# A change to a kernel

A Trainium2 kernel in raw Bass. Each change is traced through the code before it is run; then its result is given, and at the end why.

## The inputs

From the reference program:

~~~python
D_MODEL = 1024
BATCH = 1
SEQ = 256
DEPTH = 1
CHUNK = 64
EPS = 1e-6
GDN_HEADS = 8
GDN_DK = 128
GDN_DV = 128
GDN_QK = GDN_HEADS * GDN_DK
GDN_V = GDN_HEADS * GDN_DV
CONV_W = 4
RWKV_HEAD = 64
RWKV_WIDTH = D_MODEL
RWKV_HEADS = RWKV_WIDTH // RWKV_HEAD
DECAY_LORA = 64
AAA_LORA = 64
GATE_LORA = 128
RWKV_GN_EPS = 64e-5
GDN_QKV_COLS = 2 * GDN_QK + GDN_V
RWKV_COLS = 3 * RWKV_WIDTH + DECAY_LORA + AAA_LORA + GATE_LORA
IN_WIDTHS = (GDN_QKV_COLS, GDN_V, GDN_HEADS, GDN_HEADS, RWKV_COLS, D_MODEL, D_MODEL)
N_IN_COLS = GDN_QKV_COLS + GDN_V + 2 * GDN_HEADS + RWKV_COLS + 2 * D_MODEL
N_EXPERTS = 32
TOP_K = 4
D_FF = D_MODEL
SWIGLU_ALPHA = 1.702
SWIGLU_LIMIT = 7.0
MOE_BLOCK = 128
kernel_name = "hybrid_gdn_rwkv7_moe_block"
_drawn_inputs = setup_inputs
def setup_inputs(seed: int = 0) -> dict:
    key = jax.random.key(seed)
    ks = jax.random.split(key, 32)
    f32 = jnp.float32
    L, D = DEPTH, D_MODEL
    nrm = lambda k, shape, s: jax.random.normal(k, shape, f32) * s
    dt = jnp.exp(jax.random.uniform(ks[4], (L, GDN_HEADS), f32, math.log(1e-3), math.log(1e-1)))
    w0_base = jnp.linspace(-6.0, -1.0, RWKV_WIDTH, dtype=f32)
    return {
        "x": nrm(ks[0], (BATCH, SEQ, D), 1.0),
        "norm_mix": 1.0 + nrm(ks[1], (L, D), 0.1),
        "w_in": nrm(ks[2], (L, D, N_IN_COLS), D ** -0.5),
        "gdn_conv": nrm(ks[3], (L, CONV_W, GDN_QKV_COLS), CONV_W ** -0.5),
        "gdn_A_log": jnp.log(jax.random.uniform(ks[5], (L, GDN_HEADS), f32, 1.0, 16.0)),
        "gdn_dt_bias": dt + jnp.log(-jnp.expm1(-dt)),
        "gdn_norm": 1.0 + nrm(ks[6], (L, GDN_DV), 0.1),
        "rwkv_mu": jax.random.uniform(ks[7], (L, RWKV_COLS), f32),
        "rwkv_w0": w0_base + nrm(ks[8], (L, RWKV_WIDTH), 0.1),
        "rwkv_w2": nrm(ks[9], (L, DECAY_LORA, RWKV_WIDTH), 0.1),
        "rwkv_a0": nrm(ks[10], (L, RWKV_WIDTH), 0.1),
        "rwkv_a2": nrm(ks[11], (L, AAA_LORA, RWKV_WIDTH), AAA_LORA ** -0.5),
        "rwkv_g2": nrm(ks[12], (L, GATE_LORA, RWKV_WIDTH), GATE_LORA ** -0.5),
        "rwkv_k_k": 0.85 + nrm(ks[13], (L, RWKV_WIDTH), 0.05),
        "rwkv_k_a": 1.0 + nrm(ks[14], (L, RWKV_WIDTH), 0.05),
        "rwkv_r_k": nrm(ks[15], (L, RWKV_HEADS, RWKV_HEAD), 0.1),
        "rwkv_ln_w": 1.0 + nrm(ks[16], (L, RWKV_WIDTH), 0.1),
        "rwkv_ln_b": nrm(ks[17], (L, RWKV_WIDTH), 0.02),
        "proj_a": nrm(ks[18], (L, GDN_V, D), GDN_V ** -0.5),
        "proj_b": nrm(ks[19], (L, RWKV_WIDTH, D), RWKV_WIDTH ** -0.5),
        "w_out": nrm(ks[20], (L, D, D), D ** -0.5),
        "norm_ffn": 1.0 + nrm(ks[21], (L, D), 0.1),
        "router_w": nrm(ks[22], (L, D, N_EXPERTS), D ** -0.5),
        "router_b": nrm(ks[23], (L, N_EXPERTS), 0.01),
        "w_gate_up": nrm(ks[24], (L, N_EXPERTS, D, 2 * D_FF), D ** -0.5),
        "b_gate_up": nrm(ks[25], (L, N_EXPERTS, 2 * D_FF), 0.02),
        "w_down": nrm(ks[26], (L, N_EXPERTS, D_FF, D), D_FF ** -0.5),
        "b_down": nrm(ks[27], (L, N_EXPERTS, D), 0.02),
        "norm_final": 1.0 + nrm(ks[28], (D,), 0.1),
    }
def setup_inputs(seed=0):
    import zlib
    import numpy as np
    out = dict(_drawn_inputs(seed))
    spreads = {}
    factors = {'b_gate_up': 5.396, 'b_down': 6.261}
    for name, (base, spread) in spreads.items():
        noise = np.random.default_rng([zlib.crc32(name.encode()), seed]).standard_normal(out[name].shape)
        drawn = base * np.exp(spread * noise) if base else spread * noise
        out[name] = __import__('jax').numpy.asarray(drawn.astype(out[name].dtype))
    for name, factor in factors.items():
        out[name] = (out[name] * factor).astype(out[name].dtype)
    return out
~~~

## The kernel

This version passes the check below. Parts that the changes do not touch are left out, as marked.

~~~python
from contextlib import ExitStack
from math import exp
import numpy as np
import concourse.bass as bass
from concourse import mybir
F32 = mybir.dt.float32
F32R = mybir.dt.float32r
I32 = mybir.dt.int32
U32 = mybir.dt.uint32
U8 = mybir.dt.uint8
ALU = mybir.AluOpType
ACT = mybir.ActivationFunctionType
AX = mybir.AxisListType
P = 128
T = 256
NT = T // P
D = 1024
KT = D // P
HEADS = 8
NE = 32
SLOTS = 64
PANEL = 512
EPS = 1e-6
GN_EPS = 64e-5
DECAY = exp(-0.5)
GLU_ALPHA, GLU_LIMIT = 1.702, 7.0
C_Q, C_K, C_V, C_Z, C_B, C_A = 0, 1024, 2048, 3072, 4096, 4104
C_R, C_RK, C_RV, C_LORA, C_GA, C_GB = 4112, 5136, 6160, 7184, 7440, 8464
K_ID, K_ONE, K_BLK, K_INC, K_STR, K_M4, K_SEL, K_IOTA, K_COL, K_UNI, K_DUO = 0, 128, 256, 384, 512, 640, 1152, 2176, 2304, 2320, 2336
K_N = 2368
LEVELS = 7
ROWS_A = 8 + 4 * 24
PB = 128
(P_MU, P_A0, P_KK, P_KA, P_RK, P_LNW, P_LNB, P_NF, P_GN) = (PB + r for r in (0, 26, 34, 42, 50, 58, 66, 74, 82))
ROWS_B = 83
# ... lines 36 to 59 left out
        low = ((t[:, None] // (2 * b)) == (t[None] // (2 * b))) & ((t[:, None] // b) % 2 == 1) & ((t[None] // b) % 2 == 0)
        m[:, lv, 0], m[:, lv, 1] = low, low.T
    return c, m.reshape(P, -1)
def hybrid_block(nc, A, slots=SLOTS):
    ctx = ExitStack()
    with ctx:
        def sb(name, shape, dt=F32):
            return ctx.enter_context(nc.sbuf_tensor(name, shape, dt))
        def both_types(name, shape):
            with nc.sbuf_tensor(name + "_r", shape, F32R) as rounded:
                pass
            return sb(name, shape), rounded
        sems = {}
        def S(name):
            if name not in sems:
                sems[name] = ctx.enter_context(nc.semaphore(name))
            return sems[name]
# ... lines 77 to 86 left out
        scr, scr_r = both_types("scr", [P, 6 * 2048])
        arena, arena_r = both_types("arena", [P, 11 * 2048])
        passes = sb("passes", [1, 1], I32)
        ps = ctx.enter_context(nc.psum_tensor("ps", [P, 8, 512], F32))
        rows = scr[0:8, 10240:10240 + 6 * T].rearrange("p (w t) -> p w t", w=6)
        R = [arena[:, 2048 * r:2048 * (r + 1)] for r in range(11)]
        W3 = [r.rearrange("p (m t) -> p m t", m=8) for r in R]
        W4 = [r.rearrange("p (c m t) -> p c m t", c=2, m=8) for r in R]
        def C(k, n=P, rows_=P):
            return cst[0:rows_, k:k + n]
        ident, ones, blk = C(K_ID), C(K_ONE), C(K_BLK)
        incl, strict = C(K_INC), C(K_STR)
        def col(j):
            return cst[:, K_COL + j:K_COL + j + 1]
        def uni(h):
            return cst[:, K_UNI + 7 - h:K_UNI + 15 - h]
        def duo(m):
            return cst[:, K_DUO + 14 - 2 * m:K_DUO + 30 - 2 * m]
        def spread(m, duos=False):
            return cst[64:80, K_SEL + P * m:K_SEL + P * (m + 1)] if duos else cst[0:8, K_SEL + P * m:K_SEL + P * (m + 1)]
        def cols8(j, n=T, k=8):
            return par[:, j:j + k].unsqueeze(2).broadcast_to([P, k, n])
        panel = [ring[:, s * 4096:(s + 1) * 4096].rearrange("p (k c) -> p k c", k=KT) for s in range(3)]
        hT = W3[0]
        high = [scr_r[:, 2048 * n:2048 * (n + 1)].rearrange("p (k c) -> p k c", k=KT) for n in range(3)]
        hTh, hTl = (scr_r[:, 6144 + 2048 * n:8192 + 2048 * n].rearrange("p (k t) -> p k t", k=KT) for n in range(2))
        high2 = [arena_r[:, 2048 * r:2048 * (r + 1)].rearrange("p (k c) -> p k c", k=KT) for r in (1, 2, 9)]
        yah, yal, ybh, ybl, mgh, mgl = (arena_r[:, 2048 * r:2048 * (r + 1)].rearrange("p (k t) -> p k t", k=KT) for r in (4, 5, 3, 10, 8, 6))
        panel_r = [ring_r[:, s * 4096:(s + 1) * 4096].rearrange("p (k c) -> p k c", k=KT) for s in range(3)]
        KQ = arena[:, 2048:6144].rearrange("p (h c w t) -> p h c w t", h=8, c=2, w=2)
        AR = arena[:, 2048:6144].rearrange("p (m c w t) -> p m c w t", m=8, c=2, w=2)
        BK = arena[:, 6144:10240].rearrange("p (m c w t) -> p m c w t", m=8, c=2, w=2)
        MM = scr[:, 0:8192].rearrange("p (u w t) -> p u w t", u=16, w=4)
        TI = scr[:, 8192:10240].rearrange("p (u t) -> p u t", u=16)
        TI2 = scr[:, 8192:10240]
        GN2 = scr[0:8, 0:512]
        ON = R[1][0:8, 0:T]
        RN, RV = R[1][64:80, 0:T], R[0][64:80, 0:T]
        QDt = R[4][:, 0:1024]
        TT = scr[:, 10240:12288].rearrange("p (u t) -> p u t", u=16)
# ... lines 127 to 129 left out
        LS = ring[:, 4096:8192]
# ... lines 131 to 136 left out
        w_proj = [A[n].rearrange("l (k p) c -> p (l k) c", p=P) for n in ("proj_a", "proj_b", "w_out")]
# ... lines 138 to 164 left out
        def gu_slot(s):
            return ring[:, s * 2048:(s + 1) * 2048] if s < 6 else scr[:, (s - 6) * 2048:(s - 5) * 2048]
        def dn_slot(s):
            return scr[:, (s + 2) * 2048:(s + 3) * 2048].rearrange("p (k c) -> p k c", k=2)
        def projected(n):
            return n if n <= 8 else 2 * n - 8
        block = ctx.enter_context(nc.Block())
        first = [C_Q, C_K, C_V, C_Z, C_R, C_RK, C_RV, C_GA, C_GB]
        MM0 = 4
        HB = 6
        @block.sync
        def _(sp):
            def load(dst, src, sem):
                sp.dma_start(dst, src).then_inc(S(sem), 16)
# ... lines 179 to 202 left out
            def gate_up(it, e, s):
                sp.wait_ge(S("gu_used"), 8 * it + (s + 1))
                load(gu_slot(s), w_gu[:, bass.ds(8 * e + s, 1), :].rearrange("p k c -> p (k c)"), f"gu_in{s}")
            def down(it, e, s):
                sp.wait_ge(S("dn_used"), 4 * it + (s + 1))
                load(dn_slot(s), w_dn[:, bass.ds(8 * e + 2 * s, 2), :], f"dn_in{s}")
            def biases(it, e):
                sp.wait_ge(S("brow_used"), it + 1)
                for n in range(2):
                    load(brow[n], b_gu[bass.ds(e, 1), 1024 * n:1024 * (n + 1)], "brow_in")
            for q in range(6):
                sp.wait_ge(*[(S("mm_ready"), MM0 + 36), (S("mm_ready"), MM0 + 38), (S("gg_ready"), 4),
                             (S("pj_ready"), 2), (S("pj_ready"), 4), (S("pj_ready"), 6)][q])
                load(panel[(20 + q) % 3], w_proj[q // 2][:, :, PANEL * (q % 2):PANEL * (q % 2 + 1)], f"panel_in{(20 + q) % 3}")
                if q == 1:
                    sp.wait_ge(S("rot_ready"), 2)
                    for s in (6, 7):
                        gate_up(0, 0, s)
                    for s in range(4):
                        down(0, 0, s)
            sp.wait_ge(S("pj_ready"), 8)
            load(rt_w, A["router_w"].rearrange("l (k p) e -> p (l k) e", p=P), "rt_in")
            load(rt_b, A["router_b"], "rt_in")
            load(bdn, A["b_down"].rearrange("l e c -> (l e) c"), "bdn_in")
            load(nfb, A["norm_final"].rearrange("(a d) -> a d", a=1).partition_broadcast(P).rearrange("p a d -> p (a d)"), "nf_in")
            biases(0, 0)
            for s, before in ((4, 8), (5, 8), (0, 12), (1, 12), (2, 16), (3, 16)):
                sp.wait_ge(S("pj_ready"), before)
                gate_up(0, 0, s)
            def expert(it, e):
                for s in range(8):
                    gate_up(it, e, s)
                biases(it, e)
                for s in range(4):
                    down(it, e, s)
# ... lines 238 to 249 left out
        def _(pe):
# ... lines 251 to 324 left out
            def inverse(v):
                WS = R[9] if v else R[0]
# ... lines 327 to 418 left out
            SG = R[0].rearrange("p (c d) -> p c d", c=2)
# ... lines 420 to 432 left out
            for m in range(8):
                ins = mm(ps[:, (3, 6, 7, 2)[m // 2], T * (m % 2):T * (m % 2 + 1)], spread(m, True), RN, start=True, stop=True)
                if m % 2:
                    ins.then_inc(S("norm_spread"), 1)
            pe.wait_ge(S("norm_used"), 16)
            pe.wait_ge(S("rrk_ready"), 1)
            for q in range(4):
                mm(ps[:, (2, 3, 6, 7)[q], :], blk, SQ[:, 512 * q:512 * (q + 1)], start=True, stop=True).then_inc(S("rbn_ready"), 1)
            V = R[0].rearrange("p (c d) -> p c d", c=2)
            for hf in range(2):
                pe.wait_ge(S("prep_done"), hf + 1)
                if hf:
                    pe.wait_ge(S("rot_read"), 1)
                for u in range(16):
                    m, p, c = 4 * hf + u // 4, (u // 2) % 2, u % 2
                    q = slice(64 * p, 64 * p + 64)
                    b = (0, 1, 4, 5)[u % 4]
# ... lines 450 to 466 left out
                YS, KB = R[9][:, 0:512], R[9][:, 1024:2048]
                SS = R[9][:, 512:768]
                U0, U1 = scr[:, 8192:8704], scr[:, 8704:9216]
                for h in range(8):
                    ins = mm(ps[:, 0, 64 * h:64 * h + 64], MM[:, 2 * h, 2, :], vh(0, h), start=True, stop=True)
                ins.then_inc(S("ry_ready"), 1)
                for w in range(2):
                    for m in range(4):
                        ins = tr(ps[:, 2 + w, P * m:P * (m + 1)], BK[:, 4 * hf + m, 0, w, :], ident)
                ins.then_inc(S("rkb_ready"), 1)
                pe.wait_ge(S("ry_copied"), 2 * hf + 1)
                for h in range(8):
                    ins = mm(ps[:, 1, 64 * h:64 * h + 64], TT[:, 2 * h, :], YS[:, 64 * h:64 * h + 64], start=True, stop=True)
                ins.then_inc(S("ru_ready"), 1)
                pe.wait_ge(S("ru_copied"), 2 * hf + 1)
                pe.wait_ge(S("rkb_copied"), hf + 1)
                for h in range(8):
                    m, p = h // 2, h % 2
                    out = ps[64 * p:64 * p + 64, 4, 64 * m:64 * m + 64]
                    mm(out, KB[:, 512 + P * m + 64 * p:512 + P * m + 64 * p + 64], vh(0, h), start=True, stop=False)
                    ins = mm(out, KB[:, P * m + 64 * p:P * m + 64 * p + 64], U0[:, 64 * h:64 * h + 64], start=False, stop=True)
                ins.then_inc(S("rs_ready"), 1)
                pe.wait_ge(S("rs_copied"), hf + 1)
                for h in range(8):
                    m, p = h // 2, h % 2
                    q = slice(64 * p, 64 * p + 64)
                    out = ps[:, 5 + 2 * p, 64 * m:64 * m + 64]
                    mm(out, AR[q, 4 * hf + m, 1, 0, :], SS[q, 64 * m:64 * m + 64], start=True, stop=False)
                    ins = mm(out, MM[:, 2 * h + 1, 2, :], vh(1, h), start=False, stop=True)
                ins.then_inc(S("ry_ready"), 1)
                pe.wait_ge(S("ry_copied"), 2 * hf + 2)
                for h in range(8):
                    ins = mm(ps[:, 6, 64 * h:64 * h + 64], TT[:, 2 * h + 1, :], YS[:, 64 * h:64 * h + 64], start=True, stop=True)
                ins.then_inc(S("ru_ready"), 1)
                pe.wait_ge(S("ru_copied"), 2 * hf + 2)
                for h in range(8):
                    m, p = h // 2, h % 2
                    q = slice(64 * p, 64 * p + 64)
# ... lines 505 to 509 left out
                    ins = mm(o1, SS[q, 64 * m:64 * m + 64], AR[q, 4 * hf + m, 1, 1, :], start=False, stop=True)
                ins.then_inc(S("rot_ready"), 1)
            pe.wait_ge(S("rot_read"), 2)
            for q in range(4):
                mm(ps[:, 4 + q, :], blk, R[10][:, 512 * q:512 * (q + 1)], start=True, stop=True).then_inc(S("rmu_ready"), 1)
            pe.wait_ge(S("rmu_read"), 4)
            for m in range(8):
                ins = mm(ps[:, 4 + m // 2, T * (m % 2):T * (m % 2 + 1)], LS[:, 1024 + P * m:1024 + P * (m + 1)], lora[:, 1, :], start=True, stop=True)
                if m % 2:
                    ins.then_inc(S("gg_ready"), 1)
            def branch(u, yh, yl):
                pe.wait_ge(S("low_ready"), 36 + u + 1)
                for f in range(2):
                    for k in range(KT):
                        out = ps[:, u, T * f:T * (f + 1)]
                        c0 = P * (2 * (u % 2) + f)
                        wh, wl = high2[u % 3][:, k, P * f:P * (f + 1)], panel_r[(20 + u // 2) % 3][:, k, c0:c0 + P]
                        mm(out, wh, yh[:, k, :], start=k == 0, stop=False)
                        mm(out, wh, yl[:, k, :], start=False, stop=False)
                        ins = mm(out, wl, yh[:, k, :], start=False, stop=k == KT - 1)
                ins.then_inc(S("pj_ready"), 1)
            pe.wait_ge(S("input_low"), 2)
            branch(0, yah, yal)
            pe.wait_ge(S("gg_read"), 4)
            for m in range(8):
                pe.wait_ge(S("rvs_ready"), m // 2 + 1)
                ins = mm(ps[64:80, 4, 0:T], duo(m), R[0][:, T * m:T * (m + 1)], start=m == 0, stop=m == 7)
            ins.then_inc(S("norm_sums"), 1)
            branch(1, yah, yal)
            pe.wait_ge(S("norm_inverse"), 4)
            for m in range(8):
                ins = mm(ps[:, 4 + m // 2, T * (m % 2):T * (m % 2 + 1)], spread(m, True), RV, start=True, stop=True)
                if m % 2:
                    ins.then_inc(S("norm_spread"), 1)
            branch(2, yah, yal)
            branch(3, yah, yal)
            pe.wait_ge(S("yb_low"), 1)
            for u in range(4, 8):
                branch(u, ybh, ybl)
            for n in range(2):
                for half in range(2):
                    hp = 8 + 2 * n + half
                    pe.wait_ge(S("low_ready"), 36 + hp + 1)
                    for c in range(NT):
                        for k in range(KT):
                            if hp == 8 and c == 0 and k % 2 == 0:
                                pe.wait_ge(S("merged_low"), k // 2 + 1)
                            out, w = ps[:, 2 * n + c, T * half:T * (half + 1)], slice(P * c, P * (c + 1))
                            wh, wl = high2[hp % 3][:, k, :], panel_r[(24 + n) % 3][:, k, T * half:T * (half + 1)]
                            mm(out, mgh[:, k, w], wh, start=k == 0, stop=False)
                            mm(out, mgh[:, k, w], wl, start=False, stop=False)
                            ins = mm(out, mgl[:, k, w], wh, start=False, stop=k == KT - 1)
                        ins.then_inc(S("pj_ready"), 1)
            pe.wait_ge(S("h2_ready"), 1)
            for k in range(KT):
# ... lines 565 to 585 left out
            def gated_bias(bank):
                c, n = bank // 2, bank % 2
                mm(ps[:, bank, :], gT[:, P * c:P * (c + 1)], bdn[:, 512 * n:512 * (n + 1)], start=True, stop=False, skip_group_check=True)
            def scatter(par_, banks=range(4), last=False):
                for bank in banks:
                    c, n = bank // 2, bank % 2
                    ins = mm(ps[:, bank, :], PgT[:, par_, c, :], ysb[:, par_, 512 * n:512 * (n + 1)], start=False, stop=last, skip_group_check=True)
                return ins
            def gather(half):
                for k in range(4):
                    for c in range(NT):
                        kk = 4 * half + k
                        ins = mm(ps[:, 7, P * k:P * (k + 1)], H2[:, c, P * kk:P * (kk + 1)], Psel[:, c, :], start=c == 0, stop=c == NT - 1)
                ins.then_inc(S("xg_ready"), 1)
            def expert(it, pair, par_, q):
                pe.wait_ge(S("xg_copied"), it + 2 - q)
                for k in range(KT):
                    if q == 0 and k == 2:
                        for c in range(NT):
                            ins = tr(ps[:, 7, P * c:P * (c + 1)], Pgat[:, c, :], ident)
                        ins.then_inc(S("pt_ready"), 1)
                    pe.wait_ge(S(f"gu_in{k}"), 16 * it + 16)
                    for n in range(4):
                        s = slice(64 * (n % 2), 64 * (n % 2) + 64)
                        ins = mm(ps[s, 4 + n // 2, :], xgT[:, par_, k, 64 * q:64 * q + 64], gu_slot(k)[:, 512 * n:512 * (n + 1)],
                                 start=k == 0, stop=False, skip_group_check=True)
                    ins.then_inc(S("gu_used"), 1)
                pe.wait_ge(S("brow_in"), 32 * it + 32)
                for n in range(4):
                    s = slice(64 * (n % 2), 64 * (n % 2) + 64)
                    ins = mm(ps[s, 4 + n // 2, :], cst[0:1, K_ONE:K_ONE + 64], brow[n // 2][:, 512 * (n % 2):512 * (n % 2 + 1)],
                             start=False, stop=True, skip_group_check=True)
                ins.then_inc(S("brow_used"), 1)
                pe.wait_ge(S("sel_made"), pair + 2)
                pe.wait_ge(S("pt_copied") if q == 0 else S("xg_copied"), pair + 1 if q == 0 else it + 2)
                gather(q)
                pe.wait_ge(S("y_copied"), it + 1)
                scatter(1 - par_, (2 * q,))
                pe.wait_ge(S("h_ready"), it + 1)
                for j in range(4):
                    ins = tr(ps[:, 6, P * j:P * (j + 1)], act_h[:, P * j:P * (j + 1)], ident)
                ins.then_inc(S("at_ready"), 1)
                scatter(1 - par_, (2 * q + 1,))
                pe.wait_ge(S("at_copied"), it + 1)
                for kk in range(KT):
                    b, half, sub = kk // 4, (kk // 2) % 2, kk % 2
                    if kk % 2 == 0:
                        pe.wait_ge(S(f"dn_in{kk // 2}"), 16 * it + 16)
                    for n in range(2):
                        ins = mm(ps[64 * n:64 * n + 64, 6, :], actT[:, 2 * b + sub, 64 * half:64 * half + 64],
                                 dn_slot(kk // 2)[:, kk % 2, 512 * n:512 * (n + 1)], start=kk == 0, stop=kk == KT - 1, skip_group_check=True)
                    if kk % 2:
                        ins.then_inc(S("dn_used"), 1)
# ... lines 639 to 656 left out
        def _(act):
# ... lines 658 to 668 left out
            def take_high(i, u):
                j, half = u // 2, u % 2
                if half == 0:
                    act.wait_ge(S(f"panel_in{(1 + j) % 3}"), 48 * i + 16 * (j // 3 + (3 if (1 + j) % 3 == 0 else 1)))
                act.wait_ge(S("mm_ready"), 18 * i + (MM0 + u))
                af(high[u % 3], panel[(1 + j) % 3][:, :, 256 * half:256 * half + 256], ACT.Copy).then_inc(S("high_ready"), 1)
# ... lines 675 to 742 left out
            for h in range(HEADS):
                o = 1024 * (h % 2)
                DM, EG = TI2[:, o:o + 256], TI2[:, o + 768:o + 896]
# ... lines 746 to 748 left out
            def inverse(v):
                WS = R[9] if v else R[0]
# ... lines 751 to 763 left out
            U = scr[:, 8192:10240]
# ... lines 765 to 795 left out
            for hf in range(2):
# ... lines 797 to 801 left out
                for c in range(NT):
# ... lines 803 to 808 left out
                            ins = af(pair[:, :, w, :], ps[:, 5 + 2 * w, 0:256].rearrange("p (m v) -> p m v", m=4), ACT.Copy)
                        ins.then_inc(S("ry_copied"), 1)
                    act.wait_ge(S("ru_ready"), 2 * hf + c + 1)
                    af(scr[:, 8192 + 512 * c:8704 + 512 * c], ps[:, (1, 6)[c], :], ACT.Copy, scale=-1.0).then_inc(S("ru_copied"), 1)
                act.wait_ge(S("rot_ready"), hf + 1)
                af(two(R[10][:, 1024 * hf:1024 * (hf + 1)]), ps[:, 2:4, :], ACT.Copy).then_inc(S("rot_read"), 1)
            def take_high2(hp):
                q, half = hp // 2, hp % 2
                if half == 0:
                    act.wait_ge(S(f"panel_in{(20 + q) % 3}"), 16 * (7, 9, 11, 8, 10, 12)[q])
                if hp >= 3:
                    act.wait_ge(S("pj_ready"), projected(hp - 2))
                af(high2[hp % 3], panel[(20 + q) % 3][:, :, T * half:T * (half + 1)], ACT.Copy).then_inc(S("high_ready"), 1)
            take_high2(0)
            act.wait_ge(S("norm_used"), 12)
            af(yah, W3[5], ACT.Copy).then_inc(S("input_high"), 1)
            for q in range(4):
                act.wait_ge(S("rmu_read"), q + 1)
                af(R[0][:, 512 * q:512 * (q + 1)], R[10][:, 512 * q:512 * (q + 1)], ACT.Square).then_inc(S("rvs_ready"), 1)
            take_high2(1)
            take_high2(2)
            act.wait_ge(S("norm_sums"), 4)
            af(RV, ps[64:80, 4, 0:T], ACT.Sqrt, scale=1.0 / 64, bias=cst[64:80, K_COL + 2:K_COL + 3]).then_inc(S("norm_roots"), 1)
            take_high2(3)
            act.wait_ge(S("yb_ready"), 1)
            af(ybh, W3[10], ACT.Copy).then_inc(S("input_high"), 1)
            for hp in range(4, 8):
                take_high2(hp)
            for q in range(4):
                act.wait_ge(S("merged"), q + 1)
                af(mgh[:, 2 * q:2 * q + 2, :], W3[6][:, 2 * q:2 * q + 2, :], ACT.Copy).then_inc(S("merged_high"), 1)
                if q < 3:
                    take_high2(8 + q)
# ... lines 842 to 852 left out
            def expert(it):
                act.wait_ge(S("glu_ready"), it + 1)
                af(sgm, glu, ACT.Sigmoid, scale=GLU_ALPHA).then_inc(S("sig_ready"), 1)
# ... lines 856 to 867 left out
        def _(dve):
            V = nc.vector
            steps = [0]
            def then(ins):
                steps[0] += 1
                ins.then_inc(S("dve_step"), 1)
                dve.wait_ge(S("dve_step"), steps[0])
            def bc(ap, n, axis=2, shape=None):
                return ap.unsqueeze(axis).broadcast_to(shape)
# ... lines 877 to 952 left out
                V.tensor_tensor(v, v, ps[:, 4 + h % 2, :].rearrange("p (w c t) -> p w c t", w=2, c=2), ALU.mult).then_inc(S("norm_used"), 1)
# ... lines 954 to 959 left out
            def differences(h):
                dve.wait_ge(S("head_ready"), h + 1)
                for c in range(NT):
                    ins = V.tensor_scalar(work(h)[0][:, P * c:P * (c + 1)], ps[:, 2 * (h % 4), P * c:P * (c + 1)], tb[:, 0, c, h:h + 1], 0.0, ALU.subtract, ALU.min)
                ins.then_inc(S("gd_ready"), 1)
            differences(0)
            for h in range(HEADS):
                b = 2 * (h % 4)
                DM, DI, DS, EG = work(h)
# ... lines 969 to 1012 left out
            X = R[0][:, 0:1024]
# ... lines 1014 to 1026 left out
                V.tensor_tensor(o, ps[:, (2, 3, 6, 7)[q], :], o, ALU.mult).then_inc(S("norm_used"), 1)
# ... lines 1028 to 1052 left out
                V.tensor_tensor(o, ps[:, (3, 6, 7, 2)[q], :], o, ALU.mult).then_inc(S("norm_used"), 1)
# ... lines 1054 to 1064 left out
                else:
                    dve.wait_ge(S("rbk_ready"), 1)
                V.tensor_tensor(BK[:, m, :, 0, :], m4(AA)[:, m], En[:, m], ALU.mult).then_inc(S("prep_done"), 1)
            dve.wait_ge(S("prep_done"), 2)
            for hf in range(2):
                for u in range(16):
                    dve.wait_ge(S("rm_ready"), 16 * hf + u + 1)
# ... lines 1072 to 1081 left out
                dve.wait_ge(S("rs_ready"), hf + 1)
                V.tensor_tensor(R[9][:, 512:768].rearrange("p (m v) -> p m v", m=4), ps[:, 4, 0:256].rearrange("p (m v) -> p m v", m=4),
                                dsc[:, 4 * hf:4 * hf + 4].unsqueeze(2).broadcast_to([P, 4, 64]), ALU.mult).then_inc(S("rs_copied"), 1)
            dve.wait_ge(S("rot_read"), 2)
            for q in range(4):
                o = R[10][:, 512 * q:512 * (q + 1)]
                dve.wait_ge(S("rmu_ready"), q + 1)
                V.scalar_tensor_tensor(out=o, in0=ps[:, 4 + q, :], scalar=-1.0 / 64, in1=o, op0=ALU.mult, op1=ALU.add).then_inc(S("rmu_read"), 1)
            dve.wait_ge(S("rmu_read"), 4)
            dve.wait_ge(S("r8_ready"), 1)
# ... lines 1092 to 1097 left out
            dve.wait_ge(S("gg_read"), 4)
            dve.wait_ge(S("norm_roots"), 4)
            V.reciprocal(RV, RV).then_inc(S("norm_inverse"), 1)
            for m in range(8):
                o = R[10][:, T * m:T * (m + 1)]
                dve.wait_ge(S("norm_spread"), m // 2 + 17)
                ins = V.scalar_tensor_tensor(out=o, in0=o, scalar=par[:, P_LNW + m:P_LNW + m + 1], in1=ps[:, 4 + m // 2, T * (m % 2):T * (m % 2 + 1)],
                                             op0=ALU.mult, op1=ALU.mult)
                if m % 2:
                    ins.then_inc(S("norm_used"), 1)
            dve.wait_ge(S("norm_used"), 20)
            V.tensor_tensor(R[10], R[10], R[8], ALU.add).then_inc(S("yb_ready"), 1)
            dve.wait_ge(S("input_high"), 3)
            V.tensor_tensor(ybl, W3[10], ybh.bitcast(F32), ALU.subtract).then_inc(S("yb_low"), 1)
            def merged_low(q):
                dve.wait_ge(S("merged_high"), q + 1)
                k = slice(2 * q, 2 * q + 2)
                V.tensor_tensor(mgl[:, k, :], W3[6][:, k, :], mgh[:, k, :].bitcast(F32), ALU.subtract).then_inc(S("merged_low"), 1)
            for u in range(8):
                q = u % 4
                ga, g = (R[r][:, 512 * q:512 * (q + 1)] for r in (6, 6 + u // 4))
                dve.wait_ge(S("pj_ready"), u + 1)
                then(V.tensor_tensor(g, ps[:, u, :], g, ALU.mult))
                if u >= 4:
                    V.tensor_tensor(ga, ga, g, ALU.add).then_inc(S("merged"), 1)
                if u >= 5:
                    merged_low(q - 1)
            merged_low(3)
            for n in range(2):
                for c in range(NT):
                    dve.wait_ge(S("pj_ready"), 11 + 4 * n + c)
                    o = x[:, c, 512 * n:512 * (n + 1)]
                    V.tensor_tensor(o, ps[:, 2 * n + c, :], o, ALU.add).then_inc(S("x1_ready"), 1)
# ... lines 1131 to 1170 left out
            def choose():
                for q in range(2):
                    for c in range(NT):
                        s = slice(64 * q, 64 * q + 64)
                        V.tensor_scalar(Psel[:, c, s], iot[:, s], cur[:, q, c:c + 1], None, ALU.is_equal)
                        ins = V.tensor_scalar(Pgat[:, c, s], iot[:, s], cur[:, q, c:c + 1], cur[:, q, 2 + c:3 + c], ALU.is_equal, ALU.mult)
                ins.then_inc(S("sel_made"), 1)
# ... lines 1178 to 1193 left out
            def take_tokens(halves_before, par_, half):
                k = slice(4 * half, 4 * half + 4)
                dve.wait_ge(S("xg_ready"), halves_before + 1)
                V.tensor_tensor(xgT[:, par_, k, :], ps[:, 7, :].rearrange("p (k s) -> p k s", k=4), nfeat[:, k, :], ALU.mult).then_inc(S("xg_copied"), 1)
            def expert(it, pair, e, par_, q):
                if q == 0:
                    dve.wait_ge(S("pt_ready"), pair + 1)
                    V.tensor_copy(PgT[:, par_, :, :].rearrange("p c t -> p (c t)"), ps[:, 7, 0:T]).then_inc(S("pt_copied"), 1)
                    V.tensor_copy(cur, tab[:, bass.ds(e + 2, 2), :]).then_inc(S("cur_ready"), 1)
                    dve.wait_ge(S("cur_ready"), pair + 1)
                    choose()
                dve.wait_ge(S("brow_used"), it + 2)
                V.tensor_scalar(v2(glu), fl(0), GLU_LIMIT, None, ALU.min).then_inc(S("glu_ready"), 1)
                V.tensor_scalar(v2(lin), fl(1), GLU_LIMIT, -GLU_LIMIT, ALU.min, ALU.max).then_inc(S("moe_step"), 1)
                dve.wait_ge(S("moe_step"), 2 * it + 1)
                V.scalar_tensor_tensor(out=lin, in0=lin, scalar=1.0, in1=glu, op0=ALU.add, op1=ALU.mult).then_inc(S("moe_step"), 1)
                dve.wait_ge(S("moe_step"), 2 * it + 2)
                dve.wait_ge(S("sig_ready"), it + 1)
                V.tensor_tensor(act_h, lin, sgm, ALU.mult).then_inc(S("h_ready"), 1)
                take_tokens(it + 2, 1 - par_, q)
                dve.wait_ge(S("at_ready"), it + 1)
                V.tensor_copy(actT.rearrange("p c s -> p (c s)"), ps[:, 6, :]).then_inc(S("at_copied"), 1)
                dve.wait_ge(S("dn_used"), 4 * it + 8)
                for n in range(2):
                    ins = V.tensor_copy(ysb[64 * q:64 * q + 64, par_, 512 * n:512 * (n + 1)], ps[64 * n:64 * n + 64, 6, :])
                ins.then_inc(S("y_copied"), 1)
# ... lines 1220 to 1240 left out
        def _(pool):
            G = nc.gpsimd
            pool.wait_ge(S("input_high"), 1)
            G.tensor_tensor(hTl, hT, hTh.bitcast(F32), ALU.subtract).then_inc(S("input_low"), 1)
# ... lines 1245 to 1249 left out
                    G.tensor_tensor(low, w, high[u % 3].bitcast(F32), ALU.subtract).then_inc(S("low_ready"), 1)
# ... lines 1251 to 1263 left out
            G.tensor_copy(TT, eye).then_inc(S("tt_ready"), 1)
            pool.wait_ge(S("rbn_read"), 4)
            G.tensor_tensor(W3[8], W3[8], cols8(P_LNB), ALU.add).then_inc(S("r8_ready"), 1)
            pool.wait_ge(S("rot_ready"), 1)
            G.tensor_copy(TT, eye).then_inc(S("tt_ready"), 1)
            for hp in range(12):
                q, half = hp // 2, hp % 2
                if hp == 1:
                    pool.wait_ge(S("input_high"), 2)
                    G.tensor_tensor(yal, W3[5], yah.bitcast(F32), ALU.subtract).then_inc(S("input_low"), 1)
                pool.wait_ge(S("high_ready"), 36 + hp + 1)
                w, low = (r[(20 + q) % 3][:, :, T * half:T * (half + 1)] for r in (panel, panel_r))
                G.tensor_tensor(low, w, high2[hp % 3].bitcast(F32), ALU.subtract).then_inc(S("low_ready"), 1)
_NAMES = ["x", "norm_mix", "w_in", "gdn_conv", "gdn_A_log", "gdn_dt_bias", "gdn_norm", "rwkv_mu", "rwkv_w0", "rwkv_w2", "rwkv_a0",
          "rwkv_a2", "rwkv_g2", "rwkv_k_k", "rwkv_k_a", "rwkv_r_k", "rwkv_ln_w", "rwkv_ln_b", "proj_a", "proj_b", "w_out", "norm_ffn",
          "router_w", "router_b", "w_gate_up", "b_gate_up", "w_down", "b_down", "norm_final"]
def kernel(**inputs):
# ... lines 1281 to 1290 left out
    for full, a in arrays.items():
        aps[full[3:]] = nc.dram_tensor(full, a.shape, _mybir.dt.from_np(a.dtype), kind="ExternalInput").ap()
    aps["out"] = nc.dram_tensor("out_0", (1, T, D), F32, kind="ExternalOutput").ap()
# ... lines 1294 to 1297 left out
~~~

## The check

Each version is built for the chip and then run in the instruction-level simulator with its race detector on. The run must end, and the outputs must be finite and agree with the reference within bounds. A version can fail by a data race, a semaphore race, a deadlock, NaN or inf, wrong values, a read of memory that it has not written, or a refusal by the build. The simulator fills memory that was never written with NaN and refuses most reads of bytes that still belong to an earlier tile.

## Change 1, to the kernel above

~~~diff
--- before.py
+++ after.py
@@ -111,7 +111,7 @@
         high = [scr_r[:, 2048 * n:2048 * (n + 1)].rearrange("p (k c) -> p k c", k=KT) for n in range(3)]
         hTh, hTl = (scr_r[:, 6144 + 2048 * n:8192 + 2048 * n].rearrange("p (k t) -> p k t", k=KT) for n in range(2))
         high2 = [arena_r[:, 2048 * r:2048 * (r + 1)].rearrange("p (k c) -> p k c", k=KT) for r in (1, 2, 9)]
-        yah, yal, ybh, ybl, mgh, mgl = (arena_r[:, 2048 * r:2048 * (r + 1)].rearrange("p (k t) -> p k t", k=KT) for r in (4, 5, 3, 10, 8, 6))
+        ybh, ybl, mgh, mgl = (arena_r[:, 2048 * r:2048 * (r + 1)].rearrange("p (k t) -> p k t", k=KT) for r in (3, 10, 8, 6))
         panel_r = [ring_r[:, s * 4096:(s + 1) * 4096].rearrange("p (k c) -> p k c", k=KT) for s in range(3)]
         KQ = arena[:, 2048:6144].rearrange("p (h c w t) -> p h c w t", h=8, c=2, w=2)
         AR = arena[:, 2048:6144].rearrange("p (m c w t) -> p m c w t", m=8, c=2, w=2)
@@ -166,6 +166,7 @@
             return ring[:, s * 2048:(s + 1) * 2048] if s < 6 else scr[:, (s - 6) * 2048:(s - 5) * 2048]
         def dn_slot(s):
             return scr[:, (s + 2) * 2048:(s + 3) * 2048].rearrange("p (k c) -> p k c", k=2)
+        late_slot, late_in = (2, 0, 2, 1, 0, 2), (7, 9, 8, 11, 10, 9)
         def projected(n):
             return n if n <= 8 else 2 * n - 8
         block = ctx.enter_context(nc.Block())
@@ -210,23 +211,26 @@
                 sp.wait_ge(S("brow_used"), it + 1)
                 for n in range(2):
                     load(brow[n], b_gu[bass.ds(e, 1), 1024 * n:1024 * (n + 1)], "brow_in")
-            for q in range(6):
-                sp.wait_ge(*[(S("mm_ready"), MM0 + 36), (S("mm_ready"), MM0 + 38), (S("gg_ready"), 4),
-                             (S("pj_ready"), 2), (S("pj_ready"), 4), (S("pj_ready"), 6)][q])
-                load(panel[(20 + q) % 3], w_proj[q // 2][:, :, PANEL * (q % 2):PANEL * (q % 2 + 1)], f"panel_in{(20 + q) % 3}")
-                if q == 1:
-                    sp.wait_ge(S("rot_ready"), 2)
-                    for s in (6, 7):
-                        gate_up(0, 0, s)
-                    for s in range(4):
-                        down(0, 0, s)
+            def late_panel(q):
+                load(panel[late_slot[q]], w_proj[q // 2][:, :, PANEL * (q % 2):PANEL * (q % 2 + 1)], f"panel_in{late_slot[q]}")
+            for q, (sem, count) in enumerate((("mm_ready", MM0 + 36), ("mm_ready", MM0 + 38), ("pj_ready", 2), ("gg_ready", 4))):
+                sp.wait_ge(S(sem), count)
+                late_panel(q)
+            sp.wait_ge(S("rot_ready"), 2)
+            for s in (6, 7):
+                gate_up(0, 0, s)
+            for s in range(4):
+                down(0, 0, s)
+            for q in (4, 5):
+                sp.wait_ge(S("pj_ready"), 2 * q - 4)
+                late_panel(q)
             sp.wait_ge(S("pj_ready"), 8)
             load(rt_w, A["router_w"].rearrange("l (k p) e -> p (l k) e", p=P), "rt_in")
             load(rt_b, A["router_b"], "rt_in")
             load(bdn, A["b_down"].rearrange("l e c -> (l e) c"), "bdn_in")
             load(nfb, A["norm_final"].rearrange("(a d) -> a d", a=1).partition_broadcast(P).rearrange("p a d -> p (a d)"), "nf_in")
             biases(0, 0)
-            for s, before in ((4, 8), (5, 8), (0, 12), (1, 12), (2, 16), (3, 16)):
+            for s, before in ((2, 8), (3, 8), (0, 12), (1, 12), (4, 16), (5, 16)):
                 sp.wait_ge(S("pj_ready"), before)
                 gate_up(0, 0, s)
             def expert(it, e):
@@ -438,6 +442,13 @@
             pe.wait_ge(S("rrk_ready"), 1)
             for q in range(4):
                 mm(ps[:, (2, 3, 6, 7)[q], :], blk, SQ[:, 512 * q:512 * (q + 1)], start=True, stop=True).then_inc(S("rbn_ready"), 1)
+            def piece(u, bank, n):
+                f = n // 2
+                for k in range(4 * (n % 2), 4 * (n % 2) + 4):
+                    ins = mm(ps[:, bank, T * f:T * (f + 1)], panel[late_slot[u // 2]][:, k, P * (2 * (u % 2) + f):P * (2 * (u % 2) + f + 1)],
+                             W3[5][:, k, :], start=k == 0, stop=k == KT - 1)
+                if n == 3:
+                    ins.then_inc(S("pj_ready"), 1)
             V = R[0].rearrange("p (c d) -> p c d", c=2)
             for hf in range(2):
                 pe.wait_ge(S("prep_done"), hf + 1)
@@ -467,6 +478,10 @@
                 YS, KB = R[9][:, 0:512], R[9][:, 1024:2048]
                 SS = R[9][:, 512:768]
                 U0, U1 = scr[:, 8192:8704], scr[:, 8704:9216]
+                if hf == 0:
+                    pe.wait_ge(S("norm_used"), 12)
+                    for q in range(2):
+                        pe.wait_ge(S(f"panel_in{late_slot[q]}"), 16 * late_in[q])
                 for h in range(8):
                     ins = mm(ps[:, 0, 64 * h:64 * h + 64], MM[:, 2 * h, 2, :], vh(0, h), start=True, stop=True)
                 ins.then_inc(S("ry_ready"), 1)
@@ -474,10 +489,12 @@
                     for m in range(4):
                         ins = tr(ps[:, 2 + w, P * m:P * (m + 1)], BK[:, 4 * hf + m, 0, w, :], ident)
                 ins.then_inc(S("rkb_ready"), 1)
+                piece(2 * hf, 6, 0)
                 pe.wait_ge(S("ry_copied"), 2 * hf + 1)
                 for h in range(8):
                     ins = mm(ps[:, 1, 64 * h:64 * h + 64], TT[:, 2 * h, :], YS[:, 64 * h:64 * h + 64], start=True, stop=True)
                 ins.then_inc(S("ru_ready"), 1)
+                piece(2 * hf, 6, 1)
                 pe.wait_ge(S("ru_copied"), 2 * hf + 1)
                 pe.wait_ge(S("rkb_copied"), hf + 1)
                 for h in range(8):
@@ -486,6 +503,7 @@
                     mm(out, KB[:, 512 + P * m + 64 * p:512 + P * m + 64 * p + 64], vh(0, h), start=True, stop=False)
                     ins = mm(out, KB[:, P * m + 64 * p:P * m + 64 * p + 64], U0[:, 64 * h:64 * h + 64], start=False, stop=True)
                 ins.then_inc(S("rs_ready"), 1)
+                piece(2 * hf, 6, 2)
                 pe.wait_ge(S("rs_copied"), hf + 1)
                 for h in range(8):
                     m, p = h // 2, h % 2
@@ -494,10 +512,14 @@
                     mm(out, AR[q, 4 * hf + m, 1, 0, :], SS[q, 64 * m:64 * m + 64], start=True, stop=False)
                     ins = mm(out, MM[:, 2 * h + 1, 2, :], vh(1, h), start=False, stop=True)
                 ins.then_inc(S("ry_ready"), 1)
+                piece(2 * hf, 6, 3)
                 pe.wait_ge(S("ry_copied"), 2 * hf + 2)
                 for h in range(8):
-                    ins = mm(ps[:, 6, 64 * h:64 * h + 64], TT[:, 2 * h + 1, :], YS[:, 64 * h:64 * h + 64], start=True, stop=True)
+                    ins = mm(ps[:, 0, 64 * h:64 * h + 64], TT[:, 2 * h + 1, :], YS[:, 64 * h:64 * h + 64], start=True, stop=True)
                 ins.then_inc(S("ru_ready"), 1)
+                if hf == 0:
+                    for n in range(4):
+                        piece(1, 1, n)
                 pe.wait_ge(S("ru_copied"), 2 * hf + 2)
                 for h in range(8):
                     m, p = h // 2, h % 2
@@ -510,6 +532,7 @@
                     ins = mm(o1, SS[q, 64 * m:64 * m + 64], AR[q, 4 * hf + m, 1, 1, :], start=False, stop=True)
                 ins.then_inc(S("rot_ready"), 1)
             pe.wait_ge(S("rot_read"), 2)
+            pe.wait_ge(S("pj_taken"), 3)
             for q in range(4):
                 mm(ps[:, 4 + q, :], blk, R[10][:, 512 * q:512 * (q + 1)], start=True, stop=True).then_inc(S("rmu_ready"), 1)
             pe.wait_ge(S("rmu_read"), 4)
@@ -518,44 +541,43 @@
                 if m % 2:
                     ins.then_inc(S("gg_ready"), 1)
             def branch(u, yh, yl):
-                pe.wait_ge(S("low_ready"), 36 + u + 1)
+                pe.wait_ge(S("low_ready"), 32 + u + 1)
                 for f in range(2):
                     for k in range(KT):
                         out = ps[:, u, T * f:T * (f + 1)]
                         c0 = P * (2 * (u % 2) + f)
-                        wh, wl = high2[u % 3][:, k, P * f:P * (f + 1)], panel_r[(20 + u // 2) % 3][:, k, c0:c0 + P]
+                        wh, wl = high2[u % 3][:, k, P * f:P * (f + 1)], panel_r[late_slot[u // 2]][:, k, c0:c0 + P]
                         mm(out, wh, yh[:, k, :], start=k == 0, stop=False)
                         mm(out, wh, yl[:, k, :], start=False, stop=False)
                         ins = mm(out, wl, yh[:, k, :], start=False, stop=k == KT - 1)
                 ins.then_inc(S("pj_ready"), 1)
-            pe.wait_ge(S("input_low"), 2)
-            branch(0, yah, yal)
+            piece(3, 1, 0)
+            piece(3, 1, 1)
             pe.wait_ge(S("gg_read"), 4)
             for m in range(8):
                 pe.wait_ge(S("rvs_ready"), m // 2 + 1)
                 ins = mm(ps[64:80, 4, 0:T], duo(m), R[0][:, T * m:T * (m + 1)], start=m == 0, stop=m == 7)
             ins.then_inc(S("norm_sums"), 1)
-            branch(1, yah, yal)
+            piece(3, 1, 2)
+            piece(3, 1, 3)
             pe.wait_ge(S("norm_inverse"), 4)
             for m in range(8):
                 ins = mm(ps[:, 4 + m // 2, T * (m % 2):T * (m % 2 + 1)], spread(m, True), RV, start=True, stop=True)
                 if m % 2:
                     ins.then_inc(S("norm_spread"), 1)
-            branch(2, yah, yal)
-            branch(3, yah, yal)
             pe.wait_ge(S("yb_low"), 1)
             for u in range(4, 8):
                 branch(u, ybh, ybl)
             for n in range(2):
                 for half in range(2):
                     hp = 8 + 2 * n + half
-                    pe.wait_ge(S("low_ready"), 36 + hp + 1)
+                    pe.wait_ge(S("low_ready"), 32 + hp + 1)
                     for c in range(NT):
                         for k in range(KT):
                             if hp == 8 and c == 0 and k % 2 == 0:
                                 pe.wait_ge(S("merged_low"), k // 2 + 1)
                             out, w = ps[:, 2 * n + c, T * half:T * (half + 1)], slice(P * c, P * (c + 1))
-                            wh, wl = high2[hp % 3][:, k, :], panel_r[(24 + n) % 3][:, k, T * half:T * (half + 1)]
+                            wh, wl = high2[hp % 3][:, k, :], panel_r[late_slot[4 + n]][:, k, T * half:T * (half + 1)]
                             mm(out, mgh[:, k, w], wh, start=k == 0, stop=False)
                             mm(out, mgh[:, k, w], wl, start=False, stop=False)
                             ins = mm(out, mgl[:, k, w], wh, start=False, stop=k == KT - 1)
@@ -809,30 +831,26 @@
                             ins = af(pair[:, :, w, :], ps[:, 5 + 2 * w, 0:256].rearrange("p (m v) -> p m v", m=4), ACT.Copy)
                         ins.then_inc(S("ry_copied"), 1)
                     act.wait_ge(S("ru_ready"), 2 * hf + c + 1)
-                    af(scr[:, 8192 + 512 * c:8704 + 512 * c], ps[:, (1, 6)[c], :], ACT.Copy, scale=-1.0).then_inc(S("ru_copied"), 1)
+                    af(scr[:, 8192 + 512 * c:8704 + 512 * c], ps[:, (1, 0)[c], :], ACT.Copy, scale=-1.0).then_inc(S("ru_copied"), 1)
                 act.wait_ge(S("rot_ready"), hf + 1)
                 af(two(R[10][:, 1024 * hf:1024 * (hf + 1)]), ps[:, 2:4, :], ACT.Copy).then_inc(S("rot_read"), 1)
             def take_high2(hp):
                 q, half = hp // 2, hp % 2
                 if half == 0:
-                    act.wait_ge(S(f"panel_in{(20 + q) % 3}"), 16 * (7, 9, 11, 8, 10, 12)[q])
-                if hp >= 3:
+                    act.wait_ge(S(f"panel_in{late_slot[q]}"), 16 * late_in[q])
+                if hp >= 7:
                     act.wait_ge(S("pj_ready"), projected(hp - 2))
-                af(high2[hp % 3], panel[(20 + q) % 3][:, :, T * half:T * (half + 1)], ACT.Copy).then_inc(S("high_ready"), 1)
-            take_high2(0)
-            act.wait_ge(S("norm_used"), 12)
-            af(yah, W3[5], ACT.Copy).then_inc(S("input_high"), 1)
+                af(high2[hp % 3], panel[late_slot[q]][:, :, T * half:T * (half + 1)], ACT.Copy).then_inc(S("high_ready"), 1)
             for q in range(4):
                 act.wait_ge(S("rmu_read"), q + 1)
                 af(R[0][:, 512 * q:512 * (q + 1)], R[10][:, 512 * q:512 * (q + 1)], ACT.Square).then_inc(S("rvs_ready"), 1)
-            take_high2(1)
-            take_high2(2)
+            take_high2(4)
             act.wait_ge(S("norm_sums"), 4)
             af(RV, ps[64:80, 4, 0:T], ACT.Sqrt, scale=1.0 / 64, bias=cst[64:80, K_COL + 2:K_COL + 3]).then_inc(S("norm_roots"), 1)
-            take_high2(3)
+            take_high2(5)
             act.wait_ge(S("yb_ready"), 1)
             af(ybh, W3[10], ACT.Copy).then_inc(S("input_high"), 1)
-            for hp in range(4, 8):
+            for hp in range(6, 8):
                 take_high2(hp)
             for q in range(4):
                 act.wait_ge(S("merged"), q + 1)
@@ -1065,6 +1083,10 @@
                 else:
                     dve.wait_ge(S("rbk_ready"), 1)
                 V.tensor_tensor(BK[:, m, :, 0, :], m4(AA)[:, m], En[:, m], ALU.mult).then_inc(S("prep_done"), 1)
+            def gated(u, bank):
+                g = R[6][:, 512 * u:512 * (u + 1)]
+                dve.wait_ge(S("pj_ready"), u + 1)
+                V.tensor_tensor(g, ps[:, bank, :], g, ALU.mult).then_inc(S("pj_taken"), 1)
             dve.wait_ge(S("prep_done"), 2)
             for hf in range(2):
                 for u in range(16):
@@ -1082,6 +1104,8 @@
                 dve.wait_ge(S("rs_ready"), hf + 1)
                 V.tensor_tensor(R[9][:, 512:768].rearrange("p (m v) -> p m v", m=4), ps[:, 4, 0:256].rearrange("p (m v) -> p m v", m=4),
                                 dsc[:, 4 * hf:4 * hf + 4].unsqueeze(2).broadcast_to([P, 4, 64]), ALU.mult).then_inc(S("rs_copied"), 1)
+                for u in (0, 1) if hf == 0 else (2,):
+                    gated(u, (6, 1)[u % 2])
             dve.wait_ge(S("rot_read"), 2)
             for q in range(4):
                 o = R[10][:, 512 * q:512 * (q + 1)]
@@ -1098,6 +1122,7 @@
             dve.wait_ge(S("gg_read"), 4)
             dve.wait_ge(S("norm_roots"), 4)
             V.reciprocal(RV, RV).then_inc(S("norm_inverse"), 1)
+            gated(3, 1)
             for m in range(8):
                 o = R[10][:, T * m:T * (m + 1)]
                 dve.wait_ge(S("norm_spread"), m // 2 + 17)
@@ -1107,20 +1132,19 @@
                     ins.then_inc(S("norm_used"), 1)
             dve.wait_ge(S("norm_used"), 20)
             V.tensor_tensor(R[10], R[10], R[8], ALU.add).then_inc(S("yb_ready"), 1)
-            dve.wait_ge(S("input_high"), 3)
+            dve.wait_ge(S("input_high"), 2)
             V.tensor_tensor(ybl, W3[10], ybh.bitcast(F32), ALU.subtract).then_inc(S("yb_low"), 1)
             def merged_low(q):
                 dve.wait_ge(S("merged_high"), q + 1)
                 k = slice(2 * q, 2 * q + 2)
                 V.tensor_tensor(mgl[:, k, :], W3[6][:, k, :], mgh[:, k, :].bitcast(F32), ALU.subtract).then_inc(S("merged_low"), 1)
-            for u in range(8):
-                q = u % 4
-                ga, g = (R[r][:, 512 * q:512 * (q + 1)] for r in (6, 6 + u // 4))
-                dve.wait_ge(S("pj_ready"), u + 1)
-                then(V.tensor_tensor(g, ps[:, u, :], g, ALU.mult))
-                if u >= 4:
-                    V.tensor_tensor(ga, ga, g, ALU.add).then_inc(S("merged"), 1)
-                if u >= 5:
+            dve.wait_ge(S("pj_taken"), 4)
+            for q in range(4):
+                ga, gb = (R[r][:, 512 * q:512 * (q + 1)] for r in (6, 7))
+                dve.wait_ge(S("pj_ready"), q + 5)
+                then(V.tensor_tensor(gb, ps[:, 4 + q, :], gb, ALU.mult))
+                V.tensor_tensor(ga, ga, gb, ALU.add).then_inc(S("merged"), 1)
+                if q:
                     merged_low(q - 1)
             merged_low(3)
             for n in range(2):
@@ -1266,13 +1290,10 @@
             G.tensor_tensor(W3[8], W3[8], cols8(P_LNB), ALU.add).then_inc(S("r8_ready"), 1)
             pool.wait_ge(S("rot_ready"), 1)
             G.tensor_copy(TT, eye).then_inc(S("tt_ready"), 1)
-            for hp in range(12):
+            for hp in range(4, 12):
                 q, half = hp // 2, hp % 2
-                if hp == 1:
-                    pool.wait_ge(S("input_high"), 2)
-                    G.tensor_tensor(yal, W3[5], yah.bitcast(F32), ALU.subtract).then_inc(S("input_low"), 1)
-                pool.wait_ge(S("high_ready"), 36 + hp + 1)
-                w, low = (r[(20 + q) % 3][:, :, T * half:T * (half + 1)] for r in (panel, panel_r))
+                pool.wait_ge(S("high_ready"), 32 + hp + 1)
+                w, low = (r[late_slot[q]][:, :, T * half:T * (half + 1)] for r in (panel, panel_r))
                 G.tensor_tensor(low, w, high2[hp % 3].bitcast(F32), ALU.subtract).then_inc(S("low_ready"), 1)
 _NAMES = ["x", "norm_mix", "w_in", "gdn_conv", "gdn_A_log", "gdn_dt_bias", "gdn_norm", "rwkv_mu", "rwkv_w0", "rwkv_w2", "rwkv_a0",
           "rwkv_a2", "rwkv_g2", "rwkv_k_k", "rwkv_k_a", "rwkv_r_k", "rwkv_ln_w", "rwkv_ln_b", "proj_a", "proj_b", "w_out", "norm_ffn",
~~~

### Trace

1. The hunks in order.
- `yah`/`yal` go (R4, R5). ybh, ybl, mgh, mgl keep R3, R10, R8, R6.
- `late_slot`/`late_in` replace `(20 + q) % 3` and its counts.
- SP: `late_panel` in four early loads, scr prefetches, then q = 4, 5. The expert prefetch order changes.
- PE: `piece(u, bank, n)` does plain fp32 matmuls of the panel with W3[5] into bank 6 or 1. U1 moves from bank 6 to bank 0. There is a new `pj_taken` wait; branches 0 to 3 go.
- ACT: `ru_copied` reads bank 0 for c = 1; `take_high2` starts at hp 4; the yah copy goes.
- DVE: `gated(u, bank)` reads bank 6 or 1, multiplies R6, increments `pj_taken`. The merge loop keeps only the second branch. `input_high` 3 becomes 2.
- Pool: loop from hp 4, base 32, no yal.

2. Do the panel counts agree? The old counts imply 6 earlier loads in slot 2, 8 in slot 0, 10 in slot 1. New: slot 2 takes q = 0, 2, 5 as 7, 8, 9; slot 0 takes q = 1, 4 as 9, 10; slot 1 takes q = 3 as 11. `late_in` = (7, 9, 8, 11, 10, 9) matches.

3. Are panels overwritten too early? q = 2 fills slot 2 at `pj_ready` 2, after pieces 0 and 1 have read it. q = 3 fills slot 1 (LS) at `gg_ready` 4, after the last LS matmul. q = 4 fills slot 0 at 4, after pieces 2 and 3. q = 5 fills slot 2 at 6, after branches 4 and 5. Expert weights: 2, 3 (slot 1) at 8; 0, 1 (slot 0) at 12, when hp 8 and 9 have added 2 each; 4, 5 (slot 2) at 16. All closed by those counts.

4. Can SP block the machine? It waits for `pj_ready` 2 before `rot_ready` 2. PE reaches pieces 0 and 1 in hf 0, needing only panels q = 0, 1, already issued. `gg_ready` 4 needs no scr prefetch. No cycle there.

5. High/low counts. Pool for hp 4 waits `high_ready` 37, the first new increment after 36. `branch(4)` waits `low_ready` 37. high2 indices: hp 4 to R2, 5 to R9, 6 to R1, 7 to R2 again. hp 7 waits `projected(5)` = 5, which is the end of branch 4. hp 8 waits 6, the end of branch 5, for R9. The first R2 and R9 writes follow ACT's `rot_ready` 2. `input_high` is 1 for hTh and 2 for ybh, so DVE's 2 is right.

6. Piece operands. W3[5] was read by ACT after `norm_used` 12 before; PE now waits the same count. panel is [128,128] stationary, W3[5] [128,256] moving, both fp32: legal. For u = 3, f = 1 the columns are 384:512 of panel 1, feature block 7, matching R6 columns 1792:2048. Does the split accumulation survive? In bank 6, n = 0, 1 finish cols 0:256 before n = 2 starts cols 256:512, and clearing bits leaves the data. No printed matmul uses bank 6 between the four parts, and U1 moved to bank 0. The values are sound.

7. U1 in bank 0. Its former content, Y0, is copied out by `ry_copied` 2·hf+1, which PE has waited. ACT's `(1, 0)[c]` matches. In hf 1 the first rm matmul writes bank 0; PE has waited `ru_copied` 2. Closed.

8. `gated(0, 6)`: PE's next printed write of bank 6 is in hf 1, `piece(2, 6, 0)`. By then PE needs MM for hf 1, which DVE forms from `rm_ready` 17 on, after its `gated` calls in program order. The PE waits on that data are in left-out lines, but the data dependence requires them. `gated(2, 6)`: the `rmu` matmul into bank 6 waits `pj_taken` 3. Closed.

9. `gated(1, 1)`: in hf 0 PE runs `piece(1, 1, n)`, four parts, ending with `pj_ready` = 2. DVE then reads `ps[:, 1, :]` and sets `pj_taken` to 2. What does PE write in bank 1 next? After `ru_copied` 2 come the rot matmuls, whose results ACT reads from banks 2 and 3. Then hf = 1: `prep_done` 2 (already met, since DVE waits it before its loop), `rot_read` 1 (ACT, resting on `rot_ready` 1), and the u loop with `b = (0, 1, 4, 5)[u % 4]`. u = 0 writes bank 0; u = 1 writes bank 1.

10. Does any wait put the u = 1 write after DVE's read? `pj_taken` is waited on PE only once, at 3, after the whole hf loop. `rot_read` comes from ACT, and ACT's printed waits there (`ru_ready`, `rot_ready`) are on PE. `rs_copied` 1 precedes `gated(0)` on DVE. The lines after `b = ...` (450 to 466) are left out and unchanged. A wait there freeing the rotating bank would concern its user four units back, u = 13 of hf 0, which DVE finished long before `gated(1)`. In those unchanged lines, only a wait on DVE's hf 1, u = 0 product would order it, and that would defeat the four-bank rotation. In the former version bank 1's last reader at this point was ACT's U0 copy, covered by `ru_copied`; no old wait needed to cover a DVE read.

11. Could timing close it? After `pj_ready` 2 PE does the rot matmuls and waits for one ACT copy, so DVE may usually finish first, but that is no ordering. DVE may also be late, since `gated(0)` and the rs product precede it. The Trainium skill (PSUM page) says a TensorE write and a VectorE access in the same bank and quadrant must be semaphore-guarded; the hardware does not arbitrate.

12. Remaining places. `gated(3, 1)`: `piece(3, 1)` starts after PE's hf 1 U0 was copied; the next bank 1 writes are hp 8, after `merged_low`, behind `gated(3)` on DVE. It needs `pj_ready` 4, which PE gives before waiting `norm_inverse` 4, already raised by DVE's reciprocal: no cycle. The merge waits `pj_taken` 4 before adding into R6. The writer of R6 and the first use of bank 6 against the rbn readers lie in left-out lines; DVE readers are ordered through MM.

13. The weighing: slots, counts, values and progress close. Bank 1 between hf 0 and hf 1 does not: DVE's `gated(1, 1)` read and PE's hf 1, u = 1 write have no printed ordering, and the one `pj_taken` wait comes too late. The forecast is a data race on PSUM bank 1, with some doubt left by lines 450 to 466.

Verdict before the run: it fails with a data race (chance of passing: 25 in 100).

### Result

The version failed with a data race.

~~~text
PsumBankConflict: PSUM bank conflict (core 0): PE WRITE(ps) and the earlier DVE READ(ps) both use PSUM bank 1, partitions 0-31, and nothing orders them: the earlier instruction is DVE instruction #399 and engine PE is only synchronized with DVE instructions through #397.
Prior Instruction I-5489 : DVE TensorTensor wait:S[pj_ready]>=2 out=[dt.float32@arena_set+12800:[[22528, 128], [1, 512]]] in=[dt.float32@ps_set+512:[[4096, 128], [1, 512]], dt.float32@arena_set+12800:[[22528, 128], [1, 512]]] op=AluOpType.mult  update:S[pj_taken]++1
Current Instruction I-2331 :  PE Matmult out=[dt.float32@ps_set+512:[[4096, 128], [1, 256]]] in=[dt.float32@arena_set+4352:[[22528, 64], [1, 256]], dt.float32@arena_set+8448:[[22528, 64], [1, 128]]] start_tensor_calc=True stop_tensor_calc=True tile_size=(64, 128) tile_position=(0, 0) 
~~~

## Trying a fix

Steps 9 and 10 found this: DVE #399 is `gated(1, 1)`, waiting `pj_ready` 2, and I-2331 is PE's hf 1, u = 1 write to bank 1, synchronized only through #397. PE must wait `pj_taken` 2 before that loop; the count also covers `gated(0, 6)`.

~~~diff
--- before.py
+++ after.py
@@ -455,4 +455,5 @@
                 if hf:
                     pe.wait_ge(S("rot_read"), 1)
+                    pe.wait_ge(S("pj_taken"), 2)
                 for u in range(16):
                     m, p, c = 4 * hf + u // 4, (u // 2) % 2, u % 2
~~~

The count 2 is reached only when both `gated` calls of hf 0 are complete, so PE's bank 1 write follows the read. No cycle arises: PE gives `pj_ready` 2 and `rs_ready` 1 before this wait. `gated(2, 6)` needs `pj_ready` 3, given after it, so its increment cannot race. The remaining doubt is a hidden second fault resting on left-out users of R6 or the banks; passing is likely. Chance of passing: 87 in 100.

The patched version passed the check.

The pass confirms that PE's wait for `pj_taken` 2 orders both hf 0 `gated` reads before the next trip's bank writes, and that the run ends. It cures the fault. The patched version was not run on a chip. The wait also holds back u = 0, which writes bank 0 and does not need it; placed just before the u = 1 write, it would keep that overlap. No run tested that place.

## Why change 1 failed

The rule is from the PSUM page of the Trainium skill: a TensorE write and a VectorE access to one bank and quadrant at once raise `PSUM_COLLISION`, with no arbitration. Before the change, the last printed reader of bank 1 at this point was ACT's U0 copy, which PE's `ru_copied` wait covered. A chip whose timing overlaps the write and the DVE read would be harmed; this was not run.

The trace in hindsight. Steps 9 and 10 decided it, and they hold: the message names their bank and their pair of engines. The Matmult's first operand offset, 4352, is m = 4, c = 1 of `AR`, which gives hf 1, u = 1.

Step 10 left a doubt about waits in lines 450 to 466. The message settles it for this write, since no such wait had brought PE past the `gated(1, 1)` read.

Steps 8 and 12 argued partly from unprinted PE waits on DVE's products. The patched version's pass leaves those arguments standing in the simulator, but for `gated(0, 6)` it does not test them alone, because the new wait covers that read too. No second fault showed.

To carry over. When a change gives a PSUM bank a new reader on another engine inside a loop, find the bank's next writer, which may be in the following trip, and check that some wait, direct or through another engine, orders that write after the read. A wait after the loop comes too late for a writer inside it.
